# A change to a kernel

A Trainium2 kernel in raw Bass. Each change is traced through the code before it is run; then its result is given, and at the end why.

## The inputs

From the reference program:

~~~python
D_MODEL = 1024
BATCH = 1
SEQ = 1024
DEPTH = 1
HEAD_DIM = 64
N_HEADS = 8
N_KV_HEADS = 2
GQA_GROUP = N_HEADS // N_KV_HEADS
ATTN_WIDTH = N_HEADS * HEAD_DIM
KV_WIDTH = N_KV_HEADS * HEAD_DIM
POOL_WIDTH = D_MODEL // 2
POOL_WINDOWS = (2, 4, 8, 16)
N_POOL_GROUPS = len(POOL_WINDOWS)
POOL_GROUP_DIM = POOL_WIDTH // N_POOL_GROUPS
MAX_POOL_WINDOW = max(POOL_WINDOWS)
IN_WIDTH = ATTN_WIDTH + 2 * KV_WIDTH + POOL_WIDTH
MIX_WIDTH = ATTN_WIDTH + POOL_WIDTH
WINDOW = 128
BLOCK = 128
ROT_DIM = HEAD_DIM // 4
ROPE_THETA = 500000.0
D_FF = 4 * D_MODEL
N_MOD = 6
EPS = 1e-6
MAX_START = 1024
kernel_name = "hybrid_swa_sink_pool_adaln_block"
_drawn_inputs = setup_inputs
def setup_inputs(seed: int = 0) -> dict:
    key = jax.random.key(seed)
    ks = jax.random.split(key, 20)
    f32 = jnp.float32
    nrm = lambda k, shape, s: jax.random.normal(k, shape, f32) * s
    x = nrm(ks[0], (BATCH, SEQ, D_MODEL), 1.0)
    c = nrm(ks[1], (BATCH, D_MODEL), 1.0)
    start = jax.random.randint(ks[2], (BATCH, 1), 0, MAX_START, dtype=jnp.int32)
    positions = (start + jnp.arange(SEQ, dtype=jnp.int32)[None, :]).astype(jnp.int32)
    return {
        "x": x,
        "c": c,
        "positions": positions,
        "w_ada": nrm(ks[3], (DEPTH, D_MODEL, N_MOD * D_MODEL), 0.5 * D_MODEL ** -0.5),
        "b_ada": nrm(ks[4], (DEPTH, N_MOD * D_MODEL), 0.01),
        "norm1_g": 1.0 + nrm(ks[5], (DEPTH, D_MODEL), 0.05),
        "w_in": nrm(ks[6], (DEPTH, D_MODEL, IN_WIDTH), D_MODEL ** -0.5),
        "q_norm_g": 1.0 + nrm(ks[7], (DEPTH, HEAD_DIM), 0.05),
        "k_norm_g": 1.0 + nrm(ks[8], (DEPTH, HEAD_DIM), 0.05),
        "attn_sinks": nrm(ks[9], (DEPTH, N_HEADS), 0.5),
        "pool_w": nrm(ks[10], (DEPTH, N_POOL_GROUPS, POOL_GROUP_DIM, POOL_GROUP_DIM), POOL_GROUP_DIM ** -0.5),
        "pool_scale": 1.0 + nrm(ks[11], (DEPTH, POOL_WIDTH), 0.1),
        "w_o": nrm(ks[12], (DEPTH, MIX_WIDTH, D_MODEL), MIX_WIDTH ** -0.5),
        "norm2_g": 1.0 + nrm(ks[13], (DEPTH, D_MODEL), 0.05),
        "w_mlp_in": nrm(ks[14], (DEPTH, D_MODEL, D_FF), D_MODEL ** -0.5),
        "w_mlp_out": nrm(ks[15], (DEPTH, D_FF, D_MODEL), D_FF ** -0.5),
    }
def setup_inputs(seed=0):
    import zlib
    import numpy as np
    out = dict(_drawn_inputs(seed))
    spreads = {}
    factors = {'b_ada': 3.505,
     'norm1_g': 5.162,
     'q_norm_g': 8.0,
     'k_norm_g': 8.0,
     'attn_sinks': 200.0,
     'pool_scale': 2.726,
     'norm2_g': 7.256}
    for name, (base, spread) in spreads.items():
        noise = np.random.default_rng([zlib.crc32(name.encode()), seed]).standard_normal(out[name].shape)
        drawn = base * np.exp(spread * noise) if base else spread * noise
        out[name] = __import__('jax').numpy.asarray(drawn.astype(out[name].dtype))
    for name, factor in factors.items():
        out[name] = (out[name] * factor).astype(out[name].dtype)
    return out
~~~

## The kernel

This version passes the check below. Parts that the changes do not touch are left out, as marked.

~~~python
from contextlib import ExitStack
import concourse.bass as bass
import numpy as np
from concourse import mybir
P = 128
F32 = mybir.dt.float32
F32R = mybir.dt.float32r
BF16 = mybir.dt.bfloat16
I32 = mybir.dt.int32
ALU = mybir.AluOpType
ACT = mybir.ActivationFunctionType
AX_X = mybir.AxisListType.X
# ... lines 13 to 20 left out
FB = 256
# ... lines 22 to 33 left out
def build(nc, x, c, positions, w_ada, b_ada, norm1_g, w_in, q_norm_g, k_norm_g, attn_sinks,
# ... lines 35 to 37 left out
    FF = w_mlp_in.shape[2]
# ... lines 39 to 46 left out
    KD = D // P
    NBLK = FF // FB
# ... lines 49 to 62 left out
    with ExitStack() as ctx:
        def sem(name):
            return ctx.enter_context(nc.semaphore(name))
# ... lines 66 to 151 left out
        chain = over("w2_sums", [P, NBLK, HS], AT_H)
# ... lines 153 to 157 left out
        act_scr = nc.dram_tensor("act_scratch", [7, NBLK, P, HS], F32, kind="Internal").ap()
# ... lines 159 to 209 left out
        mod_taken = sem("mod_taken")
# ... lines 211 to 229 left out
        attn_shifted = sem("attn_shifted")
        mix_hi, mix_lo = sem("mix_hi"), sem("mix_lo")
        wo_used = sem("wo_used")
        x2_gated = sem("x2_gated")
        x2_ready, x2_squared, x2_root, x2_scaled = sem("x2_ready"), sem("x2_squared"), sem("x2_root"), sem("x2_scaled")
# ... lines 235 to 240 stand in the diff
        head_done, head_relu, head_kept, head_mixed = sem("head_done"), sem("head_relu"), sem("head_kept"), sem("head_mixed")
        w1_summed, w1_hi, w1_lo = sem("w1_summed"), sem("w1_hi"), sem("w1_lo")
        up_done, first_kept, c11_relu, c11_kept, up_mixed = (sem("up_done"), sem("first_kept"), sem("c11_relu"),
                                                             sem("c11_kept"), sem("up_mixed"))
        act_stored = [sem(f"act_stored{q}") for q in range(7)]
        raw2_in = [sem(f"raw2_in{j}") for j in range(RAWS2)]
        w2_summed, op2_hi, op2_lo_pool, op2_lo_dve = sem("w2_summed"), sem("op2_hi"), sem("op2_lo_pool"), sem("op2_lo_dve")
# ... lines 248 to 259 left out
        QUADS = ("A11", "A22", "A12", "S1", "S3", "S2", "S4")
        QUAD_OF = {"P1": "A11", "P2": "A12", "P3": "S4", "P4": "A22", "P5": "S1", "P6": "S2", "P7": "S3"}
        HEAD = 2
        HEAD_HI = ((0, "A11"), (0, "A12"), (0, "A21"), (0, "A22"), (1, "A11"), (1, "A21"), (1, "A12"), (1, "A22"))
        HEAD_SUMS = ((0, "C11"), (0, "C21"), (1, "C11"), (1, "C21"), "B12", (0, "C12"), (0, "C22"), (1, "C12"), (1, "C22"))
        HEAD_OUT = tuple((b, c_) for b in range(2) for c_ in ("C11", "C21", "C12", "C22"))
        HEAD_BANK = {(0, "C11"): 0, (0, "C21"): 6, (1, "C11"): 7, (1, "C21"): 4, (0, "C12"): 1, (0, "C22"): 2,
# ... lines 267 to 273 stand in the diff
                    "P4": ("B11", "B21"), "P3": ("B22",)}
        STEPS = len(DOWN) * NBLK
        Y_STEPS = ([("U2", j) for j in range(4)] + [(n, j) for j in range(4) for n in ("Y11g", "Y11")]
                   + [("U3", j) for j in range(4)] + [(n, j) for j in range(4) for n in ("Y22s", "Y22g", "Y22")]
                   + [(n, j) for j in range(4) for n in ("Y21s", "Y21g", "Y21")]
                   + [(n, j) for j in range(4) for n in ("Eg", "E")] + [("Y12g", j) for j in range(4)] + [("Y12", 3)])
        Y_COUNT = {what: n + 1 for n, what in enumerate(Y_STEPS)}
        def head_op(b, quad):
            if b == 0 and quad in ("A11", "A12"):
                return w1head[:, int(quad[2]) - 1, :, :, :]
            return w1op[:, {(0, "A21"): 8, (0, "A22"): 3, (1, "A11"): 4, (1, "A12"): 5, (1, "A21"): 6,
                            (1, "A22"): 7}[b, quad], :, :, :]
        def head_sum(b, c_):
            return HEAD_SUMS.index((b, c_)) + 1
        def head_out(b, c_):
            return HEAD_OUT.index((b, c_)) + 1
        def head_lo_made(eng, b, quad):
            if b == 0 and quad in ("A11", "A12"):
                eng.wait_ge(head_lo_pool, int(quad[2]))
            else:
                eng.wait_ge(head_lo_dve, HEAD_HI.index((b, quad)) - 1)
        def up_count(b, name):
# ... lines 296 to 301 stand in the diff
            quad = QUAD_OF[name]
            return {"A11": 4 * (b % 2), "A12": 4 * (b % 2) + 1, "S1": 2, "S2": 3, "S3": 6, "A22": 7, "S4": 8}[quad]
        def w1_landed(eng, b, j):
            eng.wait_ge(raw_in[2 * (b % 2) + j], 16 * (MLP_USE + 1 + b // 2))
        def w1_quad(b, quad):
            piece = [raw[:, 2 * (b % 2) + j, :].rearrange("p (k n) -> p k n", k=NK) for j in range(2)]
            return {"A11": piece[0][:, :, 0:P], "A12": piece[1][:, :, 0:P], "A21": piece[0][:, :, P:FB],
                    "A22": piece[1][:, :, P:FB], "S1": w1sum[:, 0, :, :], "S2": w1sum[:, 1, :, :],
                    "S3": w1sum[:, 2, :, :], "S4": piece[0][:, :, P:FB]}[quad]
        def act_quad(quad):
            q = QUADS.index(quad)
            return actq_a[:, q, :] if q < 4 else actq_b[:, q - 4, :]
        def x2T_bank(i, h):
            return bank(5 if h == 1 and i >= 3 else 3)
        def step_name(n):
            return DOWN[n // NBLK]
        def raw2_landed(eng, n):
            loads = sum(1 + len(W2_LOADS[step_name(m)]) for m in range(n % RAWS2, n + 1, RAWS2))
            eng.wait_ge(raw2_in[n % RAWS2], 16 * loads)
# ... lines 321 to 328 stand in the diff
            def step(self, ins):
                ins.then_inc(self.s, 1)
                self.n += 1
            def wait(self):
                self.eng.wait_ge(self.s, self.base + self.n)
        def x2_part(i):
            return 0 if i < 4 else 1 if i < 7 else 2
        def landed(eng, piece):
            n = place[piece]
            buf, use, _ = buffer_of(n)
            eng.wait_ge(raw_in[buf], 16 * use)
            return piece_at(n)
        def wo_lo_made(eng, k):
            if k in WO_DVE:
                eng.wait_ge(wo_lo_dve, WO_DVE.index(k) + 1)
            else:
                eng.wait_ge(wo_lo_pool, WO_POOL.index(k) + 1)
        def freed(eng, n):
# ... lines 347 to 350 left out
            if kind in ("sh1", "sc1"):
                eng.wait_ge(mod_summed, k + 1 + (KD if kind == "sc1" else 0) + (kind == "sc1" and k == KD - 1))
            elif kind in adaln_jobs:
                eng.wait_ge(job_summed, KD * adaln_jobs.index(kind) + k + 1)
            elif kind == "x":
                eng.wait_ge(x2_ready, k + 1)
            elif kind == "wo":
                wo_lo_made(eng, k)
            else:
                eng.wait_ge({"wu": wu_lo, "wqkv": wqkv_lo}[kind], k + 1)
# ... lines 361 to 389 left out
        def _(sp):
            def load(n):
                kind, k = stream[n]
                freed(sp, n)
                sp.dma_start(target(kind, piece_at(n)), source(kind, k)).then_inc(raw_in[buffer_of(n)[0]], 16)
            def load_x(t):
                if t >= 2:
                    sp.wait_ge(h_lo, 2 * (t - 1))
                sp.dma_start(xh[:, t % 2, :], x_rows[t * P:(t + 1) * P, :]).then_inc(x_in[t % 2], 16)
            sp.dma_start(cin, c[0].rearrange("(p k) -> p k", k=KD)).then_inc(c_in, 16)
# ... lines 400 to 410 left out
            def keep_x2(i):
                sp.wait_ge(x2_ready, i + 1)
                sp.dma_start(x2_scr[i], slots[:, i, :]).then_inc(x2_kept[x2_part(i)], 16)
# ... lines 414 to 420 left out
            def load_w1(b):
                if b < 4:
                    head_lo_made(sp, b - 2, "A12")
                    head_lo_made(sp, b - 2, "A22")
                else:
                    sp.wait_ge(w1_lo, 7 * kept_count(b - 2))
                for j in range(2):
                    s = 2 * (b % 2) + j
                    sp.dma_start(target("w1", raw[:, s, :]), source("w1", 2 * b + j)).then_inc(raw_in[s], 16)
            def load_g2(k):
                if k == 0:
                    sp.wait_ge(head_done, head_sum(0, "C22"))
                else:
                    sp.wait_ge(job_summed, 24 + k)
                sp.dma_start(g2in[:, :], source("g2", k)).then_inc(g2_in, 16)
            def store_head(b, quad):
                c_ = {q: c for c, q in HEAD_QUAD.items()}
                if quad in ("A11", "A12", "A22"):
                    sp.wait_ge(head_kept, head_out(b, c_[quad]))
                else:
                    sp.wait_ge(head_mixed, 4 * b + ("S3", "S1", "S2", "S4").index(quad) + 1)
                q = QUADS.index(quad)
                sp.dma_start(act_scr[q, b], act_quad(quad)).then_inc(act_stored[q], 16)
# ... lines 444 to 449 stand in the diff
                sp.dma_start(act_scr[q, b], act_quad(quad)).then_inc(act_stored[q], 16)
            def load_step(n):
                name, f, s = step_name(n), n % NBLK, n % RAWS2
                if n >= RAWS2:
                    op2_made(sp, n - RAWS2)
                else:
                    sp.wait_ge(w1_lo if n < 2 else up_done, (7 * kept_count(NBLK - 2), 7 * kept_count(NBLK - 1), up_count(NBLK - 1, "P5"),
                                                            up_count(NBLK - 1, "P6"), up_count(NBLK - 1, "P4"))[n])
                q = QUADS.index(QUAD_OF[name])
                sp.wait_ge(act_stored[q], 16 * (f + 1))
                sp.dma_start(raw2[s][:, 0, :], act_scr[q, f]).then_inc(raw2_in[s], 16)
                for j, quad in enumerate(W2_LOADS[name]):
                    i, h = int(quad[1]) - 1, int(quad[2]) - 1
                    sp.dma_start(raw2[s][:, 1 + j, :], w2[f, i, :, HS * h:HS * h + HS]).then_inc(raw2_in[s], 16)
            def load_x2(part, first, h):
                for j in range(4):
                    sp.dma_start(xq[:, part, j, :], x2_scr[first + j, :, HS * h:HS * h + HS]).then_inc(xq_in[part], 16)
            def store_out(part, first, h, name):
                for j in range(4):
                    sp.wait_ge(y_mixed, Y_COUNT[name, j])
                    sp.dma_start(out_rows[(first + j) * P:(first + j + 1) * P, HS * h:HS * h + HS],
# ... lines 471 to 473 left out
            for quad in ("A11", "A12", "A22", "S3", "S1", "S2", "S4"):
                store_head(0, quad)
            load_g2(0)
            for quad in ("A11", "A12", "A22", "S3", "S1", "S2", "S4"):
                store_head(1, quad)
            for b in range(HEAD, NBLK):
                if b + 2 < NBLK:
                    load_w1(b + 2)
                elif b + 2 == NBLK:
# ... lines 483 to 485 left out
                if b > HEAD:
                    for quad in ("S3", "S1", "S2", "S4"):
                        store_quad(b - 1, quad)
                if 1 <= b - HEAD < KD:
                    load_g2(b - HEAD)
                if b + 1 == NBLK:
                    load_step(2)
                store_quad(b, "A11")
                if b + 1 == NBLK:
                    load_step(3)
                store_quad(b, "A22")
                store_quad(b, "A12")
                if b + 1 == NBLK:
                    load_step(4)
            for quad in ("S3", "S1", "S2", "S4"):
                store_quad(NBLK - 1, quad)
            for n in range(RAWS2, STEPS):
                load_step(n)
                if n == 10:
                    sp.wait_ge(up_done, 7 * kept_count(NBLK - 1))
                    for part in range(2):
                        sp.wait_ge(x2_kept[part], (64, 48)[part])
                    sp.wait_ge(x2_kept[2], 16)
# ... lines 509 to 512 left out
                if n == 76:
                    sp.wait_ge(out_quad[0], 64)
# ... lines 515 to 517 left out
                if n == 104:
                    sp.wait_ge(out_quad[1], 64)
                    load_x2(1, 0, 1)
            store_out(0, 4, 0, "Y21")
            for j in range(4):
                if j < 3:
                    sp.wait_ge(y_added, j + 1)
                else:
                    sp.wait_ge(y_mixed, Y_COUNT["Y12", 3])
                sp.dma_start(out_rows[j * P:(j + 1) * P, HS:D], yU[:, j, :]).then_inc(out_quad[2], 16)
            sp.wait_ge(out_quad[0], 128)
            sp.wait_ge(out_quad[1], 64)
            sp.wait_ge(out_quad[2], 64)
        @block.scalar
        def _(act):
# ... lines 533 to 543 left out
            def square_x(t):
# ... lines 545 to 547 left out
                nc.scalar.activation(junk, xh[:, t % 2, :], ACT.Square,
# ... lines 549 to 621 left out
            for t in range(NT):
# ... lines 623 to 641 left out
                nc.scalar.activation(squares[:, 0:AW], bank(6), ACT.Square).then_inc(q_squared, 1)
# ... lines 643 to 645 left out
                nc.scalar.activation(squares[:, AW:AW + KVW], psum[:, 3, 0:KVW], ACT.Square).then_inc(kv_squared, 1)
# ... lines 647 to 676 left out
            def square_x2(i):
# ... lines 678 to 680 left out
                nc.scalar.activation(junk2, slots[:, i, :], ACT.Square,
# ... lines 682 to 695 left out
            def hi_head(b, quad):
                if (b, quad) == (0, "A21"):
                    act.wait_ge(wo_used, 2 * NT)
                landed(act, ("w1", 2 * b + int(quad[2]) - 1))
                nc.scalar.copy(head_op(b, quad)[:, 0, :, :], w1_quad(b, quad)).then_inc(head_hi, 1)
# ... lines 701 to 709 left out
            def keep_head(b, c_):
                n, quad = head_out(b, c_), HEAD_QUAD[c_]
                act.wait_ge(head_done, head_sum(b, c_))
                if (b, c_) == (0, "C21"):
                    act.wait_ge(x2_gated, NT)
                if b == 1:
                    act.wait_ge(head_mixed, 4)
                    act.wait_ge(act_stored[QUADS.index(quad)], 16)
                nc.scalar.activation(act_quad(quad), bank(HEAD_BANK[b, c_]), ACT.Relu).then_inc(head_relu, 1)
                act.wait_ge(head_relu, n)
                nc.scalar.activation(act_quad(quad), act_quad(quad), ACT.Square).then_inc(head_kept, 1)
# ... lines 721 to 758 left out
            def hi_w1(b, name):
                quad = QUAD_OF[name]
                if b == HEAD:
                    act.wait_ge(wo_used, 2 * NT)
                    free = {"S2": (0, "C22"), "S3": "B12", "A22": (1, "C22"), "S4": "B12"}
                    if quad in free:
                        act.wait_ge(head_done, HEAD_SUMS.index(free[quad]) + 1)
                elif quad in ("A11", "A12"):
                    if b >= HEAD + 2:
                        act.wait_ge(up_done, up_count(b - 2, name))
                    else:
                        act.wait_ge(head_done, HEAD_SUMS.index("B12" if quad == "A11" else (1, "C12")) + 1)
                else:
                    act.wait_ge(up_done, up_count(b - 1, name))
                if quad in W1_SUMS:
                    act.wait_ge(w1_summed, 4 * (b - HEAD) + W1_SUMS.index(quad) + 1)
# ... lines 775 to 777 left out
            def keep_first(b):
                act.wait_ge(up_done, up_count(b, "P1"))
                if b == HEAD:
                    act.wait_ge(x2_kept[1], 48)
                else:
                    act.wait_ge(up_mixed, mix_count(b - 1, "U3"))
                nc.scalar.copy(upt[:, 0, :], bank(4 * (b % 2))).then_inc(first_kept, 1)
            def keep_c11(b):
                act.wait_ge(up_done, up_count(b, "P2"))
                if b > HEAD:
                    act.wait_ge(c11_kept, kept_count(b - 1))
                nc.scalar.activation(upt[:, 1, :], bank(4 * (b % 2)), ACT.Relu).then_inc(c11_relu, 1)
                act.wait_ge(c11_relu, kept_count(b))
                if b > HEAD:
                    act.wait_ge(up_mixed, mix_count(b - 1, "S2"))
                else:
# ... lines 794 to 799 stand in the diff
                if n >= OPS2:
                    act.wait_ge(tile_done, 4 * (n - OPS2 + 1))
                else:
                    act.wait_ge(up_done, up_count(*((NBLK - 2, "P2"), (NBLK - 1, "P6"), (NBLK - 1, "P5"), (NBLK - 1, "P6"),
                                                    (NBLK - 1, "P2"), (NBLK - 1, "P4"), (NBLK - 1, "P4"))[n]))
                o, r = op2[n % OPS2], raw2[n % RAWS2]
                if step_name(n) == "P7":
                    nc.scalar.copy(o[:, 0, 0, :], r[:, 0, :])
                    nc.scalar.copy(o[:, 0, 1, :], chain[:, n % NBLK, :]).then_inc(op2_hi, 1)
                else:
                    nc.scalar.copy(o[:, 0, :, :], r[:, 0:2, :]).then_inc(op2_hi, 1)
            for i in range(3, NT):
                if i + 1 < NT:
# ... lines 813 to 818 stand in the diff
                if i + 1 < NT:
                    hi_mix(i + 1, 1)
# ... lines 821 to 827 stand in the diff
                if i == 7:
                    hi_head(1, "A11")
                    hi_head(1, "A21")
                scale_x2(i)
            hi_head(1, "A12")
            hi_head(1, "A22")
# ... lines 834 to 837 left out
            keep_head(0, "C21")
# ... lines 839 to 841 left out
            hi_w1(HEAD, "P1")
            hi_w1(HEAD, "P5")
            keep_head(0, "C12")
            hi_t3()
            keep_head(0, "C22")
            for name in UP_NEXT[2:]:
                hi_w1(HEAD, name)
# ... lines 849 to 855 stand in the diff
                                keep_head(1, c_)
                    if name == "P2":
                        keep_c11(b)
                    if not last:
# ... lines 860 to 865 stand in the diff
                    for j in range(4):
                        act.wait_ge(tile_done, 4 * (NBLK - 1) + j + 1)
                        nc.scalar.copy(yR[:, j, :], bank(j)).then_inc(y_first, 1)
        @block.vector
        def _(dve):
# ... lines 871 to 878 left out
            own_d.step(v.tensor_tensor(silu, cin, ctmp, ALU.mult))
            own_d.wait()
            def add_piece(target_acc, piece, k, done):
                a = landed(dve, piece)
                if k == 0:
                    v.tensor_scalar(target_acc, a, silu[:, 0:1], None, ALU.mult).then_inc(done, 1)
                else:
                    v.scalar_tensor_tensor(out=target_acc, in0=a, scalar=silu[:, k:k + 1], in1=target_acc,
                                           op0=ALU.mult, op1=ALU.add).then_inc(done, 1)
            def angles():
# ... lines 889 to 891 left out
                for f in range(HALF):
                    ins = v.tensor_scalar(a0.rearrange("p (t f) -> p t f", f=HALF)[:, :, f], cols[:, 64:72],
                                          float(inv[f]), None, ALU.mult)
                own_d.step(ins)
                own_d.wait()
                own_d.step(v.tensor_scalar(a1_, a0, float(1 / (2 * np.pi)), ROUND_MAGIC, ALU.mult, ALU.add))
# ... lines 898 to 900 left out
                for part in (TWO_PI_1, TWO_PI_2, TWO_PI_3):
                    own_d.step(v.scalar_tensor_tensor(out=a0, in0=a2_, scalar=-part, in1=a0, op0=ALU.mult, op1=ALU.add))
# ... lines 903 to 905 left out
                own_d.step(v.tensor_scalar(a3, a0, -1.0, None, ALU.mult))
# ... lines 907 to 909 left out
                v.tensor_scalar(a1_, a3, -1.0, float(np.pi / 2), ALU.mult, ALU.add).then_inc(angles_ready, 1)
            for n in range(2 * KD):
# ... lines 912 to 915 left out
                elif n < 2 * KD - 1:
                    add_piece(acc_sc, ("sc1", n - KD), n - KD, mod_summed)
                else:
                    a = landed(dve, ("sc1", KD - 1))
                    for h in range(2):
                        cut = slice(512 * h, 512 * h + 512)
                        v.scalar_tensor_tensor(out=acc_sc[:, cut], in0=a[:, cut], scalar=silu[:, KD - 1:KD],
                                               in1=acc_sc[:, cut], op0=ALU.mult, op1=ALU.add).then_inc(mod_summed, 1)
                if n == KD:
                    dve.wait_ge(params_in, 16 * 9)
                    v.tensor_copy(rows[64:72, :], posi[64:72, :]).then_inc(posf_ready, 1)
                    own_d.step(v.tensor_scalar(nsink, sink, -1.0, None, ALU.mult))
                    v.tensor_tensor(poolw[:, :, :].rearrange("p g d -> p (g d)"),
                                    poolw[:, :, :].rearrange("p g d -> p (g d)"), scale_row, ALU.mult).then_inc(poolw_ready, 1)
# ... lines 930 to 932 left out
                if n == 2 * KD - 4:
                    dve.wait_ge(cols_ready, 1)
                    dve.wait_ge(mod_turned, 1)
                    v.tensor_reduce(b1, banks(0).rearrange("p (k n) -> p k n", n=P), AX_X, ALU.add).then_inc(mod_taken, 1)
                    dve.wait_ge(mod_taken, 1)
                    own_d.step(v.tensor_tensor(b1, b1, cols[:, 8 * SH1:8 * SH1 + 8], ALU.add))
            def scale_1(h):
# ... lines 940 to 946 left out
                own_d.step(v.scalar_tensor_tensor(out=a1[:, c4], in0=a1[:, c4], scalar=1.0,
                                                  in1=cols[:, 48 + 4 * h:52 + 4 * h], op0=ALU.add, op1=ALU.mult))
                own_d.wait()
            def make_h(t, h):
                if h == 0:
                    dve.wait_ge(x_turned, t + 1)
                for k in range(4 * h, 4 * h + 4):
                    ins = v.tensor_scalar(xh[:, t % 2, k * P:(k + 1) * P], banks(6 if t == 0 else 1)[:, k * P:(k + 1) * P],
                                          a1[:, k:k + 1], b1[:, k:k + 1], ALU.mult, ALU.add)
# ... lines 956 to 987 left out
            def maxes(i, kv):
# ... lines 989 to 994 left out
                elif kv == 0:
# ... lines 996 to 1002 left out
                own_d.step(v.scalar_tensor_tensor(out=negm[:, g], in0=mx[:, g], scalar=-SCALE, in1=nsink[:, g],
                                                  op0=ALU.mult, op1=ALU.min))
# ... lines 1005 to 1050 left out
            for t in range(NT):
# ... lines 1052 to 1054 left out
                if t in (2, 4):
                    dst, m = (b2, SH2) if t == 2 else (a2, SC2)
                    dve.wait_ge(mod_turned, t // 2 + 1)
                    v.tensor_reduce(dst, banks(1).rearrange("p (k n) -> p k n", n=P), AX_X, ALU.add).then_inc(mod_taken, 1)
                    dve.wait_ge(mod_taken, t // 2 + 1)
                    own_d.step(v.tensor_tensor(dst, dst, cols[:, 8 * m:8 * m + 8], ALU.add))
                    own_d.wait()
                    if t == 4:
                        own_d.step(v.scalar_tensor_tensor(out=a2, in0=a2, scalar=1.0, in1=cols[:, 56:64],
                                                          op0=ALU.add, op1=ALU.mult))
# ... lines 1065 to 1074 left out
                if t == 6:
                    for k in range(KD):
                        dve.wait_ge(job_summed, 24)
                        ins = v.scalar_tensor_tensor(out=acc[:, k * P:(k + 1) * P], in0=ident[:, :],
                                                     scalar=cols[:, 8 * G1 + k:8 * G1 + k + 1],
                                                     in1=acc[:, k * P:(k + 1) * P], op0=ALU.mult, op1=ALU.add)
# ... lines 1081 to 1105 left out
                v.tensor_tensor(qkn[:, 0:NH, :], bank(6).rearrange("p (h d) -> p h d", d=HEAD_DIM),
                                bcast(rq[:, 0:NH], 2, HEAD_DIM), ALU.mult).then_inc(q_normed, 1)
# ... lines 1108 to 1110 left out
                for e in range(NKV):
                    ins = v.tensor_scalar(qkn[:, NH + 2 * e:NH + 2 * e + 2, :],
                                          bcast(psum[:, 3, HEAD_DIM * e:HEAD_DIM * (e + 1)], 1, 2),
                                          rq[:, NH + e:NH + e + 1], None, ALU.mult)
# ... lines 1115 to 1120 left out
            def make_h2_half(i):
                dve.wait_ge(x2_turned, 2 * i + 1)
                for k in range(NK):
                    ins = v.tensor_scalar(h2F[:, i, 1, k, :], x2T_bank(i, 0)[:, k * P:(k + 1) * P],
                                          a2[:, k:k + 1], b2[:, k:k + 1], ALU.mult, ALU.add)
                ins.then_inc(h2_half[0], 1)
            def make_x2(i):
                dve.wait_ge(wo_used, 2 * i + 2)
                v.tensor_tensor(slots[:, i, :], banks(1 if i % 2 else 6), g1b[:, :], ALU.mult).then_inc(x2_gated, 1)
# ... lines 1130 to 1132 left out
            def add_g2(k):
# ... lines 1134 to 1138 left out
                if k == 0:
                    v.tensor_scalar(acc[:, :], g2in[:, :], silu[:, 0:1], None, ALU.mult).then_inc(job_summed, 1)
                else:
                    v.scalar_tensor_tensor(out=acc[:, :], in0=g2in[:, :], scalar=silu[:, k:k + 1], in1=acc[:, :],
                                           op0=ALU.mult, op1=ALU.add).then_inc(job_summed, 1)
            def bias_g2():
                for k in range(KD):
                    dve.wait_ge(job_summed, 32)
                    ins = v.scalar_tensor_tensor(out=acc[:, k * P:(k + 1) * P], in0=ident[:, :],
                                                 scalar=cols[:, 8 * G2 + k:8 * G2 + k + 1],
                                                 in1=acc[:, k * P:(k + 1) * P], op0=ALU.mult, op1=ALU.add)
                ins.then_inc(gate_biased, 1)
            def keep_g2(n, at):
                dve.wait_ge(mod_turned, 5 + n)
                v.tensor_copy(g2b[:, HS * n:HS * n + HS], bank(at)).then_inc(mod_taken, 1)
# ... lines 1154 to 1165 left out
            v.tensor_copy(g1b[:, :], banks(1)).then_inc(mod_taken, 1)
            lo_mix(1, 0)
            dve.wait_ge(mod_taken, 4)
# ... lines 1169 to 1214 left out
            def sum_third():
                dve.wait_ge(head_done, HEAD_SUMS.index("B12") + 1)
# ... lines 1217 to 1230 left out
            def lo_head(b, quad):
                dve.wait_ge(head_hi, HEAD_HI.index((b, quad)) + 1)
                o = head_op(b, quad)
                v.tensor_tensor(o[:, 1, :, :], w1_quad(b, quad), f32(o[:, 0, :, :]), ALU.subtract).then_inc(head_lo_dve, 1)
# ... lines 1235 to 1238 left out
            def sum_head(b):
                dve.wait_ge(head_kept, 4 * b + 4)
                if b == 1:
                    dve.wait_ge(act_stored[QUADS.index("S3")], 16)
                v.tensor_tensor(act_quad("S3"), act_quad("A11"), act_quad("S1"), ALU.subtract).then_inc(head_mixed, 1)
                v.tensor_tensor(act_quad("S1"), act_quad("S1"), act_quad("A22"), ALU.add).then_inc(head_mixed, 1)
                if b == 1:
                    dve.wait_ge(act_stored[QUADS.index("S2")], 16)
                dve.wait_ge(head_mixed, 4 * b + 2)
                v.tensor_tensor(act_quad("S2"), act_quad("S1"), act_quad("A11"), ALU.subtract).then_inc(head_mixed, 1)
                if b == 1:
                    dve.wait_ge(act_stored[QUADS.index("S4")], 16)
                dve.wait_ge(head_mixed, 4 * b + 3)
                v.tensor_tensor(act_quad("S4"), act_quad("A12"), act_quad("S2"), ALU.subtract).then_inc(head_mixed, 1)
            for i in range(3, NT):
# ... lines 1254 to 1261 left out
                else:
                    lo_head(0, "A21")
                    lo_head(0, "A22")
                if i > NK:
                    sum_pair(i - 1 - NK)
            for quad in ("A11", "A21", "A12", "A22"):
                lo_head(1, quad)
# ... lines 1269 to 1273 left out
            lo_t(0, 1)
            lo_t(2, 3)
            sum_third()
            lo_t(1, 2)
            lo_t3(4)
# ... lines 1279 to 1287 stand in the diff
                o = 4 * (b % 2)
                r1, u2, u3 = upt[:, 0, :], upt[:, 2, :], upt[:, 3, :]
                dve.wait_ge(up_done, up_count(b, "P6"))
                dve.wait_ge(first_kept, kept_count(b))
                if b == HEAD:
                    dve.wait_ge(x2_kept[2], 16)
                v.tensor_tensor(u2, bank(o + 1), r1, ALU.add).then_inc(up_mixed, 1)
                if b == HEAD:
                    sum_head(1)
                dve.wait_ge(up_done, up_count(b, "P7"))
                v.tensor_tensor(u3, bank(o + 1), r1, ALU.add).then_inc(up_mixed, 1)
# ... lines 1299 to 1321 stand in the diff
                mixed(b, "S1")
                v.tensor_tensor(act_quad("S2"), act_quad("S1"), act_quad("A11"), ALU.subtract).then_inc(up_mixed, 1)
                stored(b, "S4")
                mixed(b, "S2")
                v.tensor_tensor(act_quad("S4"), act_quad("A12"), act_quad("S2"), ALU.subtract).then_inc(up_mixed, 1)
                if b < HEAD + KD:
# ... lines 1328 to 1335 stand in the diff
                    return
                raw2_landed(dve, n)
                if name == "P6":
                    dve.wait_ge(up_done, 7 * kept_count(NBLK - 1))
                    own_d.step(v.tensor_tensor(chain[:, f, :], r[:, 1, :], r[:, 2, :], ALU.subtract))
                    own_d.wait()
                    v.tensor_tensor(r[:, 1, :], chain[:, f, :], r[:, 3, :], ALU.add).then_inc(w2_summed, 1)
                elif name == "P5":
# ... lines 1344 to 1348 left out
            def lo_step(n):
                dve.wait_ge(op2_hi, n + 1)
                o, r = op2[n % OPS2], raw2[n % RAWS2]
                if step_name(n) == "P7":
                    v.tensor_tensor(o[:, 1, 0, :], r[:, 0, :], f32(o[:, 0, 0, :]), ALU.subtract)
                    v.tensor_tensor(o[:, 1, 1, :], chain[:, n % NBLK, :], f32(o[:, 0, 1, :]), ALU.subtract).then_inc(op2_lo_dve, 1)
                else:
                    v.tensor_tensor(o[:, 1, :, :], r[:, 0:2, :], f32(o[:, 0, :, :]), ALU.subtract).then_inc(op2_lo_dve, 1)
            def y_done(name, j):
                dve.wait_ge(y_mixed, Y_COUNT[name, j])
            def gather(n):
                name, first = DOWN[n], 4 * (n % 2)
                for j in range(4):
                    dve.wait_ge(tile_done, 4 * (NBLK * (n + 1) - 1) + j + 1)
# ... lines 1363 to 1366 left out
                    elif name == "P2":
                        v.tensor_tensor(t, o, g2b[:, 0:HS], ALU.mult).then_inc(y_mixed, 1)
# ... lines 1369 to 1371 left out
                    elif name == "P7":
                        v.tensor_tensor(yR[:, j, :], o, yR[:, j, :], ALU.add).then_inc(y_mixed, 1)
                    elif name == "P5":
                        y_done("U3", j)
                        v.tensor_tensor(t, o, yR[:, j, :], ALU.add).then_inc(y_mixed, 1)
                        y_done("Y22s", j)
                        v.tensor_tensor(t, t, g2b[:, HS:D], ALU.mult).then_inc(y_mixed, 1)
# ... lines 1379 to 1381 left out
                    elif name == "P4":
                        v.tensor_tensor(t, yR[:, j, :], o, ALU.subtract).then_inc(y_mixed, 1)
                        y_done("Y21s", j)
                        v.tensor_tensor(t, t, g2b[:, 0:HS], ALU.mult).then_inc(y_mixed, 1)
                        dve.wait_ge(xq_in[0], 128)
                        y_done("Y21g", j)
                        v.tensor_tensor(xq[:, 0, j, :], t, xq[:, 0, j, :], ALU.add).then_inc(y_mixed, 1)
            for b in range(HEAD, NBLK):
                mix_block(b)
# ... lines 1391 to 1397 stand in the diff
            for j in range(4):
                v.tensor_tensor(yU[:, j, :], yU[:, j, :], g2b[:, HS:D], ALU.mult).then_inc(y_mixed, 1)
                dve.wait_ge(xq_in[1], 128)
                y_done("Eg", j)
                v.tensor_tensor(yU[:, j, :], yU[:, j, :], xq[:, 1, j, :], ALU.add).then_inc(y_mixed, 1)
            for j in range(4):
                dve.wait_ge(tile_done, 4 * (STEPS - 1) + j + 1)
                v.tensor_tensor(yR[:, j, :], bank(j), g2b[:, HS:D], ALU.mult).then_inc(y_mixed, 1)
# ... lines 1406 to 1408 left out
        def _(pool):
# ... lines 1410 to 1457 left out
            def normalise(i, kv):
# ... lines 1459 to 1461 left out
                g.tensor_tensor(pr[:, kv, :, 0:w], pr[:, kv, :, 0:w], bcast(rden[:, r], 2, w), ALU.mult).then_inc(normed, 1)
            def root(dst, src, n, done):
                own_p.step(g.tensor_scalar(dst, src, 1.0 / n, EPS, ALU.mult, ALU.add))
# ... lines 1465 to 1476 left out
            for t in range(NT):
# ... lines 1478 to 1490 left out
                own_p.step(g.tensor_tensor(qkn[:, 0:NH, :], qkn[:, 0:NH, :], bcast(gqk[:, 0, :], 1, NH), ALU.mult))
                own_p.step(g.tensor_tensor(qkn[:, NH:NHD, :], qkn[:, NH:NHD, :], bcast(gqk[:, 1, :], 1, 2 * NKV), ALU.mult))
# ... lines 1493 to 1496 left out
                for j in range(2):
                    own_p.step(g.tensor_tensor(rot[:, j, :, :, :], part, bcast(trig[:, t, 2 * j:2 * j + 2, :], 1, NHD),
                                               ALU.mult))
# ... lines 1500 to 1534 left out
            def sum_w1(b):
                for j in range(2):
                    w1_landed(pool, b, j)
                if b == HEAD:
# ... lines 1539 to 1542 left out
                q = {name: w1_quad(b, name) for name in ("A11", "A12", "A21", "A22", "S1", "S2", "S3", "S4")}
                g.tensor_tensor(q["S1"], q["A21"], q["A22"], ALU.add).then_inc(w1_summed, 1)
                pool.wait_ge(w1_summed, 4 * (b - HEAD) + 1)
                g.tensor_tensor(q["S2"], q["S1"], q["A11"], ALU.subtract).then_inc(w1_summed, 1)
                g.tensor_tensor(q["S3"], q["A11"], q["A21"], ALU.subtract).then_inc(w1_summed, 1)
                pool.wait_ge(w1_summed, 4 * (b - HEAD) + 3)
                g.tensor_tensor(q["S4"], q["A12"], q["S2"], ALU.subtract).then_inc(w1_summed, 1)
# ... lines 1550 to 1553 left out
            def lo_step(n):
                pool.wait_ge(op2_hi, n + 1)
                o, r = op2[n % OPS2], raw2[n % RAWS2]
                if step_name(n) == "P7":
                    g.tensor_tensor(o[:, 1, 0, :], r[:, 0, :], o[:, 0, 0, :].bitcast(F32), ALU.subtract)
                    g.tensor_tensor(o[:, 1, 1, :], chain[:, n % NBLK, :], o[:, 0, 1, :].bitcast(F32),
                                    ALU.subtract).then_inc(op2_lo_pool, 1)
                else:
                    g.tensor_tensor(o[:, 1, :, :], r[:, 0:2, :], o[:, 0, :, :].bitcast(F32), ALU.subtract).then_inc(op2_lo_pool, 1)
            def lo_head(quad):
                pool.wait_ge(head_hi, HEAD_HI.index((0, quad)) + 1)
                o = head_op(0, quad)
                g.tensor_tensor(o[:, 1, :, :], w1_quad(0, quad), o[:, 0, :, :].bitcast(F32),
                                ALU.subtract).then_inc(head_lo_pool, 1)
            for i in range(3, NT):
# ... lines 1569 to 1579 stand in the diff
            for b in range(HEAD, NBLK):
# ... lines 1581 to 1587 stand in the diff
                g.tensor_tensor(yU[:, j, :], yU[:, j, :], yR[:, j, :], ALU.add).then_inc(y_added, 1)
        @block.tensor
        def _(pe):
            mm = nc.tensor.matmul
            def tr(o, i, rows_=P):
# ... lines 1593 to 1640 left out
            def score(i, kv):
                if kv:
                    pe.wait_ge(max_ready, 2 * i + 1)
                elif i >= 1:
# ... lines 1645 to 1706 left out
            for t in range(NT):
# ... lines 1708 to 1714 left out
                if t in (2, 4):
                    pe.wait_ge(mod_taken, t // 2 + 1)
# ... lines 1717 to 1742 left out
            def project_out(i, k):
                pair = 1 if i % 2 else 6
                if k == 0:
                    if i >= 2:
                        pe.wait_ge(x2_gated, i - 1)
                    elif i == 1:
                        pe.wait_ge(mod_taken, 4)
# ... lines 1750 to 1764 left out
            def turn_x2(i, h):
# ... lines 1766 to 1769 left out
                elif h == 1:
                    pe.wait_ge(pT_lo, p_blocks(NT - 1, 1))
                    pe.wait_ge(h2_half[1], i)
                elif i >= 1:
# ... lines 1774 to 1835 left out
            def up_product(b, name):
                o = 4 * (b % 2) + {"P1": 0, "P2": 0, "P6": 1, "P7": 1, "P5": 2, "P3": 2, "P4": 3}[name]
                fresh = name in ("P1", "P6", "P5", "P4")
# ... lines 1839 to 1841 left out
                elif name == "P7":
                    pe.wait_ge(up_mixed, mix_count(b, "U2"))
                elif name == "P3":
                    pe.wait_ge(up_mixed, mix_count(b, "C22"))
                elif b < HEAD + 2:
                    pe.wait_ge(head_relu, max(n + 1 for n, out_ in enumerate(HEAD_OUT) if HEAD_BANK[out_] == o))
                elif name == "P1":
                    pe.wait_ge(c11_relu, kept_count(b - 2))
                else:
# ... lines 1851 to 1858 stand in the diff
                        x = {"P5": 0, "P6": 1, "P4": 2}[name]
                        h, l, to = TH[:, x, k, :], TL[:, x, k, :], bank(o)
                    else:
                        i, kk = {"P1": (0, k), "P2": (0, NK + k), "P3": (NK, NK + k), "P7": (NK, k)}[name]
                        h, l = h2T[:, i:i + 4, 0, kk, :], h2T[:, i:i + 4, 1, kk, :]
# ... lines 1864 to 1876 left out
            for b in range(2):
                for c_ in ("C11", "C21"):
                    if c_ == "C21":
# ... lines 1880 to 1889 left out
            for h in range(2):
                if h == 1:
                    pe.wait_ge(h2_lo_last, 2)
                for b in range(2):
                    for c_ in ("C12", "C22"):
                        ins = head_half(b, c_, "A" + c_[1] + str(h + 1), late, NK * h, h == 0, h == 1)
                        if h == 1:
                            ins.then_inc(head_done, 1)
                if h == 0:
                    ins.then_inc(head_done, 1)
# ... lines 1900 to 1906 stand in the diff
                        pe.wait_ge(up_mixed, mix_count(b - 1, "C21"))
                        mm(bank(at), ones[:, :], acc[:, HS * n:HS * n + HS], start=True, stop=True).then_inc(mod_turned, 1)
            def down_step(n):
                name, p, f = step_name(n), n // NBLK, n % NBLK
                first = 4 * (p % 2)
                fresh = name in ("P1", "P6", "P5", "P4")
                op2_made(pe, n)
                o = op2[n % OPS2]
                for j in range(4):
                    if f == 0:
                        if name == "P1":
                            pe.wait_ge(up_mixed, mix_count(NBLK - 2, "S4"))
                            pe.wait_ge(c11_relu, kept_count(NBLK - 2))
                        elif name == "P6":
                            pe.wait_ge(up_mixed, mix_count(NBLK - 1, "S4"))
                            pe.wait_ge(c11_relu, kept_count(NBLK - 1))
                        elif name == "P2":
                            pe.wait_ge(y_first, j + 1)
                        else:
                            pe.wait_ge(y_mixed, Y_COUNT[{"P7": "U2", "P5": "Y11g", "P4": "U3", "P3": "Y22s"}[name], j])
                    cut = slice(j * P, (j + 1) * P)
                    ins = three(bank(first + j), o[:, 0, 0, cut], o[:, 1, 0, cut], o[:, 0, 1, :], o[:, 1, 1, :],
                                fresh and f == 0, f == NBLK - 1, not fresh)
                    ins.then_inc(tile_done, 1)
            for n in range(STEPS):
# ... lines 1932 to 1948 left out
~~~

## The check

Each version is built for the chip and then run in the instruction-level simulator with its race detector on. The run must end, and the outputs must be finite and agree with the reference within bounds. A version can fail by a data race, a semaphore race, a deadlock, NaN or inf, wrong values, a read of memory that it has not written, or a refusal by the build. The simulator fills memory that was never written with NaN and refuses most reads of bytes that still belong to an earlier tile.

## Change 1, to the kernel above

~~~diff
--- before.py
+++ after.py
@@ -235,6 +235,7 @@
         x2_turned, h2_hi, h2_lo, h2_lo_last = sem("x2_turned"), sem("h2_hi"), sem("h2_lo"), sem("h2_lo_last")
         h2_half = [sem("h2_half0"), sem("h2_half1")]
         g2_in = sem("g2_in")
+        act_relu, act_kept = sem("act_relu"), sem("act_kept")
         x2_kept = [sem("x2_kept0"), sem("x2_kept1"), sem("x2_kept2")]
         t_made, t4_made, t3_made, t_hi, t_lo = sem("t_made"), sem("t4_made"), sem("t3_made"), sem("t_hi"), sem("t_lo")
         head_hi, head_lo_pool, head_lo_dve = sem("head_hi"), sem("head_lo_pool"), sem("head_lo_dve")
@@ -267,7 +268,8 @@
                      (1, "C12"): 3, (1, "C22"): 5}
         HEAD_QUAD = {"C11": "A11", "C21": "A12", "C12": "S1", "C22": "A22"}
         UP_NEXT = ("P1", "P5", "P6", "P2", "P7", "P4", "P3")
-        MIX = ("U2", "U3", "C22", "A22", "C21", "A12", "C12", "A21", "S3", "S1", "S2", "S4")
+        MIX = ("U2", "U3", "C22", "C21", "C12", "S3", "S1", "S2", "S4")
+        SQUARES = ("A22", "A12", "A21")
         W1_SUMS = ("S1", "S2", "S3", "S4")
         DOWN = ("P1", "P6", "P2", "P7", "P5", "P4", "P3")
         W2_LOADS = {"P1": ("B11",), "P6": ("B22", "B12", "B11"), "P2": ("B21",), "P7": (), "P5": ("B12", "B11"),
@@ -296,6 +298,8 @@
             return 7 * (b - HEAD) + UP_NEXT.index(name) + 1
         def mix_count(b, name):
             return len(MIX) * (b - HEAD) + MIX.index(name) + 1
+        def quad_kept(eng, b, name):
+            eng.wait_ge(act_kept, len(SQUARES) * (b - HEAD) + SQUARES.index(name) + 1)
         def kept_count(b):
             return b - HEAD + 1
         def w1_slot(b, name):
@@ -321,8 +325,12 @@
         def w2_summed_by(eng, n):
             if step_name(n) in ("P6", "P5", "P4"):
                 eng.wait_ge(w2_summed, sum(step_name(m) in ("P6", "P5", "P4") for m in range(n + 1)))
+        POOL_STEPS = (0, 2, 4)
         def op2_made(eng, n):
-            eng.wait_ge(op2_lo_dve if n % 2 else op2_lo_pool, n // 2 + 1)
+            if n in POOL_STEPS:
+                eng.wait_ge(op2_lo_pool, POOL_STEPS.index(n) + 1)
+            else:
+                eng.wait_ge(op2_lo_dve, n + 1 - sum(m < n for m in POOL_STEPS))
         class Chain:
             def __init__(self, eng, s, base=0):
                 self.eng, self.s, self.n, self.base = eng, s, 0, base
@@ -444,6 +452,8 @@
             def store_quad(b, quad):
                 if quad == "A11":
                     sp.wait_ge(c11_kept, kept_count(b))
+                elif quad in SQUARES:
+                    quad_kept(sp, b, quad)
                 else:
                     sp.wait_ge(up_mixed, mix_count(b, quad))
                 q = QUADS.index(quad)
@@ -794,6 +804,13 @@
                     act.wait_ge(head_mixed, 7)
                 act.wait_ge(act_stored[0], 16 * b)
                 nc.scalar.activation(act_quad("A11"), upt[:, 1, :], ACT.Square).then_inc(c11_kept, 1)
+            def square_quad(b, name):
+                n = len(SQUARES) * (b - HEAD) + SQUARES.index(name) + 1
+                a = act_quad("S1" if name == "A21" else name)
+                act.wait_ge(up_mixed, mix_count(b, {"A22": "C22", "A12": "C21", "A21": "C12"}[name]))
+                nc.scalar.activation(a, a, ACT.Relu).then_inc(act_relu, 1)
+                act.wait_ge(act_relu, n)
+                nc.scalar.activation(a, a, ACT.Square).then_inc(act_kept, 1)
             def hi_step(n):
                 raw2_landed(act, n)
                 w2_summed_by(act, n)
@@ -813,6 +830,8 @@
                     hi_mix(i + 1, 0)
                 if i == 3:
                     shift_attn(NT - 1, 1)
+                if i == 7:
+                    hi_head(0, "A12")
                 make_h2_half(i - 1)
                 hi_h2(i - 1, 0)
                 hi_h2(i - 1, 1)
@@ -821,7 +840,6 @@
                 if i == 6:
                     hi_head(0, "A11")
                 if i == 7:
-                    hi_head(0, "A12")
                     hi_head(0, "A21")
                     hi_head(0, "A22")
                 square_x2(i)
@@ -849,7 +867,13 @@
             for b in range(HEAD, NBLK):
                 last = b + 1 == NBLK
                 for n, name in enumerate(UP_NEXT):
+                    if name == "P4":
+                        square_quad(b, "A22")
+                    if name == "P3":
+                        square_quad(b, "A12")
                     if name == "P1":
+                        if b > HEAD:
+                            square_quad(b - 1, "A21")
                         keep_first(b)
                         if b == HEAD:
                             for c_ in ("C11", "C21", "C12", "C22"):
@@ -860,6 +884,7 @@
                         hi_w1(b + 1, name)
                     elif n not in (1, 6):
                         hi_step((0, 0, 1, 2, 3, 4)[n])
+            square_quad(NBLK - 1, "A21")
             for n in range(5, STEPS):
                 hi_step(n)
                 if n == NBLK + 4:
@@ -1279,9 +1304,6 @@
             sum_head(0)
             def mixed(b, name):
                 dve.wait_ge(up_mixed, mix_count(b, name))
-            def relu_square(b, quad):
-                a = act_quad(quad)
-                v.scalar_tensor_tensor(out=a, in0=a, scalar=0.0, in1=a, op0=ALU.max, op1=ALU.mult).then_inc(up_mixed, 1)
             def stored(b, quad):
                 dve.wait_ge(act_stored[QUADS.index(quad)], 16 * b)
             def mix_block(b):
@@ -1299,23 +1321,17 @@
                 stored(b, "A22")
                 mixed(b, "U3")
                 v.tensor_tensor(act_quad("A22"), bank(o + 2), u3, ALU.add).then_inc(up_mixed, 1)
-                mixed(b, "C22")
-                relu_square(b, "A22")
                 dve.wait_ge(up_done, up_count(b, "P4"))
                 stored(b, "A12")
                 v.tensor_tensor(act_quad("A12"), u3, bank(o + 3), ALU.subtract).then_inc(up_mixed, 1)
-                mixed(b, "C21")
-                relu_square(b, "A12")
                 if b + 1 == NBLK:
                     lo_step(1)
                 dve.wait_ge(up_done, up_count(b, "P3"))
                 stored(b, "S1")
                 v.tensor_tensor(act_quad("S1"), bank(o + 2), u2, ALU.add).then_inc(up_mixed, 1)
-                mixed(b, "C12")
-                relu_square(b, "S1")
                 dve.wait_ge(c11_kept, kept_count(b))
                 stored(b, "S3")
-                mixed(b, "A21")
+                quad_kept(dve, b, "A21")
                 v.tensor_tensor(act_quad("S3"), act_quad("A11"), act_quad("S1"), ALU.subtract).then_inc(up_mixed, 1)
                 v.tensor_tensor(act_quad("S1"), act_quad("S1"), act_quad("A22"), ALU.add).then_inc(up_mixed, 1)
                 stored(b, "S2")
@@ -1328,8 +1344,8 @@
                     add_g2(b - HEAD)
                 elif b == HEAD + KD:
                     bias_g2()
-                elif b < HEAD + KD + 3:
-                    keep_g2(b - HEAD - KD - 1, 3 if b % 2 else 7)
+                elif HEAD + KD + 2 <= b < HEAD + KD + 4:
+                    keep_g2(b - HEAD - KD - 2, 3 if b % 2 else 7)
             def sum_step(n):
                 name, f, r = step_name(n), n % NBLK, raw2[n % RAWS2]
                 if name not in ("P6", "P5", "P4"):
@@ -1391,7 +1407,7 @@
             for n in range(STEPS):
                 if n + 2 < STEPS:
                     sum_step(n + 2)
-                if n % 2 and n > 1:
+                if n > 1 and n not in POOL_STEPS:
                     lo_step(n)
                 if n % NBLK == 4 and n > NBLK + 4:
                     gather(n // NBLK - 1)
@@ -1569,11 +1585,11 @@
                 if i <= NK:
                     lo_h2(i - 1, 0)
                     lo_h2(i - 1, 1)
+                if i == 7:
+                    lo_head("A12")
                 root_x2(i)
                 if i == 6:
                     lo_head("A11")
-                if i == 7:
-                    lo_head("A12")
                 if i > NK:
                     lo_h2(i - 1, 0)
                     lo_h2(i - 1, 1)
@@ -1581,7 +1597,7 @@
                 sum_w1(b)
                 for name in UP_NEXT:
                     lo_w1(b, name)
-            for n in range(0, STEPS, 2):
+            for n in POOL_STEPS:
                 lo_step(n)
             for j in range(3):
                 pool.wait_ge(y_mixed, Y_COUNT["Y12g", j])
@@ -1851,8 +1867,8 @@
                     pe.wait_ge(up_mixed, mix_count(b - 2, {"P6": "U3", "P5": "C12", "P4": "C21"}[name]))
                 if b == HEAD and name in ("P5", "P6", "P7", "P4"):
                     pe.wait_ge(t_lo, {"P5": 1, "P4": 2, "P6": 3, "P7": 4}[name])
-                if b in (HEAD + KD + 2, HEAD + KD + 3) and name == "P4":
-                    pe.wait_ge(mod_taken, b - HEAD - KD + 3)
+                if b in (HEAD + KD + 3, HEAD + KD + 4) and name == "P4":
+                    pe.wait_ge(mod_taken, b - HEAD - KD + 2)
                 w = w1op[:, w1_slot(b, name), :, :, :]
                 for k in range(NK):
                     if name in ("P5", "P6", "P4"):
@@ -1900,7 +1916,7 @@
             for b in range(HEAD, NBLK):
                 for name in UP_NEXT:
                     up_product(b, name)
-                    n = b - HEAD - KD - 1
+                    n = b - HEAD - KD - 2
                     if n in (0, 1) and name == "P6":
                         at = 3 if b % 2 else 7
                         pe.wait_ge(gate_biased, 2)
~~~

### Trace

1. The hunks in order.
- New semaphores `act_relu` and `act_kept`.
- `MIX` shrinks from 12 to 9 names, and `SQUARES` is added.
- `quad_kept` is added.
- `op2_made` is rewritten with `POOL_STEPS = (0, 2, 4)`.
- `store_quad` waits on `act_kept` for A22 and A12.
- ACT gains `square_quad`.
- ACT's `hi_head(0, "A12")` moves earlier in trip i == 7.
- ACT calls `square_quad` before P4 (A22), before P3 (A12), and at the next block's P1 (A21), with one call after the loop.
- DVE loses `relu_square`, and S3 waits on `quad_kept(..., "A21")`.
- `keep_g2` moves one block later.
- DVE's `lo_step` covers every n > 1 that is not in `POOL_STEPS`.
- Pool's `lo_head("A12")` moves earlier, and its step loop has 3 trips.
- PE's `mod_taken` waits and the g2 broadcast move one block later.

2. `up_mixed` counts. `mix_block` increments for U2, U3, C22, C21, C12, S3, S1, S2 and S4, which is 9 and equals `len(MIX)`, in the same order. For b = 2, C22 is 3 and S4 is 9; for b = 15, C22 is 117 + 3 = 120. No remaining user asks for a removed name: `store_quad` routes A22 and A12 away, and `quad_kept` handles A21. The counts hold.

3. `act_kept` counts. ACT issues A22, A12, A21 per block, with A21 of block b at P1 of block b+1 and the last one after the loop. `act_relu` is waited at n = 3(b-2) + index + 1, which matches each increment. For b = 2 these are 1, 2, 3; for b = 8, 19, 20, 21; for b = 15, 40, 41, 42.

4. Does S3/S1/S2/S4 on DVE read unsquared data? `quad_kept(dve, b, "A21")` waits for 3(b-2) + 3, which implies that A22 and A12 are squared too. S3 also waits `c11_kept`. The in-place Relu and Square read what DVE wrote under `up_mixed`, with `act_relu` between them. Before C22 of the next block overwrites A22, `stored(b, "A22")` needs the DMA that itself waited on `act_kept`. That closes it.

5. `op2_made` arithmetic. DVE issues steps 1 (in the last `mix_block`), 3, 5, 6, 7 and so on. The formula gives 1 for n=1, 4-2=2 for n=3, 6-3=3 for n=5, 4 for n=6 and 112-3=109 for n=111. Pool steps 0, 2, 4 give 1, 2, 3. Each `lo_step` increments once, the P7 form included. All match.

6. g2. KD = 8, so PE broadcasts at b = 12 and 13 into banks 7 and 3 after `mix_count(b - 1, "C21")`, which frees those banks from the previous block's P4. DVE's `keep_g2` runs at the same b with the same bank. P4 of b = 13 and 14 waits `mod_taken` for 13-10+2 = 5 and 14-10+2 = 6, where 4 was reached earlier. The shift is consistent.

7. Head move. `HEAD_HI` order is kept: A11 at i = 6, A12 then A21 and A22 at i = 7. Pool's `lo_head("A12")` waits `head_hi` for 2, which ACT now supplies earlier than before. Where `w1head` is placed is in left-out lines, so whether the earlier write meets an old reader there cannot be settled.

8. Does a normal block make ACT wait on something ACT supplies later? In block b, `square_quad(b, "A22")` needs C22, hence P7 and U3, whose hi operands were made in block b-1. `square_quad(b, "A12")` needs C21, hence P4 of b, also made earlier. A21 needs C12, hence P3 of b. DVE's S3 then waits for A21 at ACT's next P1, before `keep_first(b+1)`. No loop appears in blocks 2 to 14.

9. The last block, b = 15, differs. ACT runs `elif n not in (1, 6): hi_step((0, 0, 1, 2, 3, 4)[n])`. `UP_NEXT` is P1, P5, P6, P2, P7, P4, P3, so n = 0 gives step 0, n = 2 step 1, n = 3 step 2, n = 4 step 3, and n = 5 (P4) step 4. ACT's order near the end is therefore `square_quad(15, "A22")`, `hi_step(4)`, and then at P3 `square_quad(15, "A12")`.

10. What does `hi_step(4)` need? It begins with `raw2_landed(act, 4)`: the tuple of five waits in `load_step` gives RAWS2 = 5, so the slot is 4 and the range visits only m = 4. Step 4 is P1 with one W2 load, so `raw2_in[4]` must reach 32. Only `load_step(4)` issues those DMAs.

11. Where is `load_step(4)`? SP's last trip reads: `load_step(2)`; `store_quad(b, "A11")`; `load_step(3)`; `store_quad(b, "A22")`; `store_quad(b, "A12")`; `if b + 1 == NBLK: load_step(4)`. SP holds at each `wait_ge` before it issues what follows, so `load_step(4)` comes after the wait in `store_quad(15, "A12")`.

12. Follow that wait. A12 is in `SQUARES`, so SP waits `act_kept` >= 3*13 + 2 = 41. After A22 of block 15 the value is 40. The 41st increment is `square_quad(15, "A12")` on ACT, issued after `hi_step(4)`. ACT waits for SP's DMA and SP waits for ACT's square. In the earlier version this square was DVE's `relu_square(b, "A12")`, which needed only C21, so the same order of `hi_step(4)` and `load_step(4)` had no cycle.

13. Could anything break the cycle? The ACT instruction stream is in order and its wait stands before the copy. The Trainium skill's PSUM page calls the ScalarE queue strict FIFO, and nothing behind the wait can pass it. No other writer raises `act_kept` or `raw2_in[4]`. `load_step(4)` has its own waits, but it is never reached. The cycle is independent of timing.

14. The rest: DVE's `lo_step(n)` now also runs on even steps and needs load n. SP runs up to 5 steps ahead through `op2_made(sp, n - 5)`. The left-out store trips of SP cannot be checked against gathers at 52 and 84, but the run halts before them.

15. Forecast: the certain fault is the ACT/SP cycle in the last up-projection block, met on every schedule. The earlier `w1head` write is only a possible race in unseen lines. The kernel should stop with ACT held on `raw2_in[4]` at 32 and SP held on `act_kept` at 41.

Verdict before the run: it deadlocks (chance of passing: 3 in 100).

### Result

The version deadlocked.

~~~text
DeadlockException: Deadlock detected!
simulate(): machine quiescent with 46 timeline(s) still parked — deadlock:
  core 0 I-2377: parked on SemWait { wait: SyncWait { sync_type: semaphore, id: 230, ant_name: Some("raw2_in4"), wait_mode: sem_ge_imm, wait_value: Some(32), wait_reg: None }, receive_overhead_ns: 4 }
  core 0 I-4212: parked on SemWait { wait: SyncWait { sync_type: semaphore, id: 195, ant_name: Some("act_kept"), wait_mode: sem_ge_imm, wait_value: Some(42), wait_reg: None }, receive_overhead_ns: 7 }
  core 0 I-506: parked on SemWait { wait: SyncWait { sync_type: semaphore, id: 195, ant_name: Some("act_kept"), wait_mode: sem_ge_imm, wait_value: Some(41), wait_reg: None }, receive_overhead_ns: 0 }
  core 0 I-5484: parked on SemWait { wait: SyncWait { sync_type: semaphore, id: 232, ant_name: Some("op2_hi"), wait_mode: sem_ge_imm, wait_value: Some(5), wait_reg: None }, receive_overhead_ns: 35 }
  core 0 I-9032: parked on SemWait { wait: SyncWait { sync_type: semaphore, id: 234, ant_name: Some("op2_lo_dve"), wait_mode: sem_ge_imm, wait_value: Some(2), wait_reg: None }, receive_overhead_ns: 29 }
[cut]
~~~

## Trying a fix

Step 12 found this cycle: `raw2_in4` at 32 is ACT's wait in `hi_step(4)`, and `act_kept` at 41 is SP's in `store_quad(15, "A12")`. The waits for 42, `op2_hi` 5 and `op2_lo_dve` 2 follow from it; the list is cut.

~~~diff
--- before.py
+++ after.py
@@ -870,5 +870,5 @@
                     if name == "P4":
                         square_quad(b, "A22")
-                    if name == "P3":
+                    if name == ("P4" if last else "P3"):
                         square_quad(b, "A12")
                     if name == "P1":
~~~

In block 15 the A12 square now precedes `hi_step(4)`. It needs C21, hence P4 and the block 14 A12 store, none of which waits for step 4. SP then gets 41 and reaches `load_step(4)`. Counts keep the order 40, 41, 42, and SP's loads keep their order. The remaining risk is the unrun down-projection: DVE's `lo_step(52)` now precedes a gather, which a left-out SP store trip may await. Chance of passing: 82 in 100.

The patched version passed the check.

The pass confirms the cycle and that taking the A12 square ahead of `hi_step(4)` in block 15 cures it; the patched version was not run on a chip. The left-out store trip that the forecast guessed at did no harm. SP's `load_step(4)` could instead go before the A12 store, as its waits need only P4 and an older A11 store.

## Why change 1 failed

The deciding rule is that a wait on an in-order queue must not need work issued behind it, directly or through another queue. It comes from the code's order and the skill's strict FIFO for ScalarE. Before the change, the store was fed from DVE's queue, which held nothing for step 4 ahead of that square. The skill's hang page names unsatisfiable waits as a cause, so a chip would hang too (not run).

The trace in hindsight. The forecast was right; steps 9, 11 and 12 decided it.

Step 13 is false in "No other writer raises `act_kept` or `raw2_in[4]`": `load_step(9)` and each fifth step after it also raise `raw2_in[4]`, though SP issues them after the blocked store. Step 10's "Only `load_step(4)` issues those DMAs" holds for the first 32.

Step 8's "made in block b-1" fails for b = 2, whose operands come from `hi_w1(HEAD, name)` before the block loop.

Steps 7 and 14 rested on left-out lines. The patched version keeps the moved `hi_head(0, "A12")` and the new step split, and its run ended with no fault found in either.

To carry over. When work that one queue waits for moves to another engine, list what already stands before it on that engine's in-order queue, and check in every trip, above all in a first or last trip whose order differs, that none of it waits, directly or through another queue, for something the first queue issues later.
